# A change to a kernel

A Trainium2 kernel in raw Bass. Each change is traced through the code before it is run; then its result is given, and at the end why.

## The inputs

From the reference program:

~~~python
D_MODEL = 2048
BATCH = 1
SEQ = 256
DEPTH = 1
GMLP_WIDTH = 1024
GMLP_GROUPS = 8
GMLP_GROUP_DIM = GMLP_WIDTH // GMLP_GROUPS
CHUNK = 128
ATTN_HEADS = 8
HEAD_DIM = 128
ATTN_WIDTH = ATTN_HEADS * HEAD_DIM
Q_LORA_RANK = 512
IDX_HEADS = 16
IDX_HEAD_DIM = 64
IDX_ROPE_DIM = 32
INDEX_TOPK = 256
QUERY_BLOCK = 128
ROPE_THETA = 10000.0
FFN_HIDDEN = -(-8 * D_MODEL // (3 * 256)) * 256
N_MOD = 6
NORM_EPS = 1e-6
COL_UV = 0
COL_QLAT = COL_UV + 2 * GMLP_WIDTH
COL_K = COL_QLAT + Q_LORA_RANK
COL_V = COL_K + ATTN_WIDTH
COL_KIDX = COL_V + ATTN_WIDTH
COL_IDXW = COL_KIDX + IDX_HEAD_DIM
COL_GATE = COL_IDXW + IDX_HEADS
IN_COLS = COL_GATE + 2 * D_MODEL
DEPTH_2 = 2
N_A_LAYERS = DEPTH_2 // 2
N_B_LAYERS = DEPTH_2 - N_A_LAYERS
RMS_EPS = 1e-6
E_A = D_MODEL
POOL_WINDOWS = (2, 4, 8, 16)
N_POOL_GROUPS = len(POOL_WINDOWS)
POOL_GROUP_DIM = E_A // N_POOL_GROUPS
HEADS_PER_GROUP = D_MODEL // HEAD_DIM
DILATED_PAIRS = ((128, 1), (512, 4), (2048, 16))
NEG_INF = -1e30
def setup_inputs(seed=0):
    out = dict(first_inputs(seed))
    for name, value in second_inputs(seed + 1).items():
        if name != "x":
            out[name + "_2"] = value
    return out
def setup_inputs(seed=0):
    import zlib
    import numpy as np
    out = dict(_drawn_inputs(seed))
    spreads = {}
    factors = {'gmlp_ln_b': 8.0, 'kidx_ln_b': 5.438, 'norm_kv_2': 3.58, 'norm_b_2': 3.432}
    for name, (base, spread) in spreads.items():
        noise = np.random.default_rng([zlib.crc32(name.encode()), seed]).standard_normal(out[name].shape)
        drawn = base * np.exp(spread * noise) if base else spread * noise
        out[name] = __import__('jax').numpy.asarray(drawn.astype(out[name].dtype))
    for name, factor in factors.items():
        out[name] = (out[name] * factor).astype(out[name].dtype)
    return out
~~~

## The kernel

This version passes the check below. Parts that the changes do not touch are left out, as marked.

~~~python
from contextlib import ExitStack, contextmanager
import numpy as np
import concourse.bass as bass
from concourse import mybir
F32 = mybir.dt.float32
F32R = mybir.dt.float32r
BF16 = mybir.dt.bfloat16
ALU = mybir.AluOpType
ACT = mybir.ActivationFunctionType
AX_X = mybir.AxisListType.X
P = 128
TT = 2
T = TT * P
D = 2048
KD = D // P
N = 512
UNIT = 1024
RING = 4
# ... lines 19 to 29 left out
EPS = 1e-6
# ... lines 31 to 53 left out
HALF_TILES = KD // 2
# ... lines 55 to 63 left out
MERGE0, OUT0, FFN0 = GATES0 + 64, GATES0 + 96, GATES0 + 128
# ... lines 65 to 72 left out
LATE = spaced(GATES0 + 20, 44, 44) + spaced(MERGE0, 32, 30) + spaced(OUT0, 24, 22) + spaced(FFN0 + 8, 128, 32)
# ... lines 74 to 81 left out
START_SLOTS, LATE_SLOTS = 6, 4
RING_LATE = (LATE_WIDE - 2) * KD
assert LATE[RING_LATE - 1] < FFN0 <= LATE[RING_LATE]
MODS = {unit: 1 for unit in LATE[RING_LATE:]}
LATE_SUMS = [LATE[b * KD + KD - 1] + 3 * half for b in range(LATE_WIDE) for half in range(2)]
# ... lines 87 to 91 left out
TILES_BEFORE_MERGE = TILES_BEFORE_GATES + 8
TILES_BEFORE_OUT = TILES_BEFORE_MERGE + 8
TILES_BEFORE_DOWN = TILES_BEFORE_OUT + 4 + 2 * FT
# ... lines 95 to 105 left out
class Counts:
    def __init__(self):
        self.n, self.turn, self.steps = {}, None, {}
    def at(self, name, div=1):
        n = self.n.get(name, 0) // div
        step = self.steps.get(name, 0)
        if self.turn is None or not step:
# ... lines 113 to 115 left out
    def up(self, name, k=1, div=1):
        self.n[name] = self.n.get(name, 0) + k
        return self.at(name, div)
    def slot(self, name, ring):
        assert self.turn is None or self.steps.get(name, 0) % ring == 0, name
        return self.n.get(name, 0) % ring
    @contextmanager
    def loop(self, engine, turns, **steps):
# ... lines 124 to 129 left out
        done = {k: v - first.get(k, 0) for k, v in self.n.items() if v != first.get(k, 0)}
        assert done == steps, (done, steps)
        for k, s in steps.items():
            self.n[k] = first.get(k, 0) + turns * s
def two_blocks(nc, x_in, fm_in, row_in, table_in, mask1_in, mask2_in, pool_in, ws_in, kidx_in,
               wa, wb, wc, out):
    with ExitStack() as ctx:
        def sem(name):
            return ctx.enter_context(nc.semaphore(name))
        top = [nc.sbuf_base + 127 & ~127]
        def sb(name, shape, dt=F32, at=None):
            size = int(np.prod(shape[1:])) * (2 if dt == BF16 else 4)
            if at is None:
                at = top[0] + 31 & ~31
                top[0] = at + size
            return nc.alloc_sbuf_tensor_at(name, shape, dt, offset=at)
        raw = sb("raw", [P, RING, UNIT])
        hi = sb("hi", [P, RING, UNIT], F32R)
        lo = sb("lo", [P, RING, UNIT], F32R)
        x_at = top[0]
        x = sb("x", [P, TT, D])
        tok_at = top[0]
        tok = sb("tok", [P, 2, TT, N])
        junk_x = sb("junk_x", [P, TT, D], BF16, at=tok_at)
        junk = sb("junk", [P, TT, N], BF16)
# ... lines 155 to 165 left out
        ssqp = sb("ssqp", [P, TT, 4])
        var = sb("var", [P, TT])
        std = sb("std", [P, TT])
        rstd = sb("rstd", [P, TT])
        rstd2 = sb("rstd2", [P, TT])
        stats = sb("stats", [P, TT, 2, 6])
        mv = sb("mv", [P, TT, 2])
        nmax = sb("nmax", [P, TT])
# ... lines 174 to 179 stand in the diff
        Hl = sb("Hl", [P, KD, T], F32R)
        free = top[0]
        KB = 1024
        kT = sb("kT", [P, HEADS1, T], at=free)
        k_part = sb("k_part", [P, 2, TT, N], at=free + 16 * KB)
        v = sb("v", [P, TT, GW], at=free + 8 * KB)
        qT = sb("qT", [P, HEADS1, T], at=free + 16 * KB)
        qidxT = sb("qidxT", [P, IH // 2, T], at=free + 24 * KB)
        O1 = sb("O1", [P, TT, GW], at=free + 24 * KB)
        mergedh = sb("mergedh", [P, KD, T], F32R, at=free)
        mergedl = sb("mergedl", [P, KD, T], F32R, at=free + 16 * KB)
        sg_at = free + 32 * KB
        sg = sb("sg", [P, TT, 2 * D], at=sg_at)
        xn = sb("xn", [P, TT, D], at=sg_at)
# ... lines 194 to 200 left out
        mix = sb("mix", [P, TT, D], at=sg_at)
# ... lines 202 to 204 left out
        gm1 = sb("gm1", [P, D], at=sg_at + 16 * KB)
# ... lines 206 to 225 left out
        z = sb("z", [P, TT, D], at=x_at)
# ... lines 227 to 233 left out
        fmix = sb("fmix", [P, TT, D], at=h_at)
        gm2 = sb("gm2", [P, D], at=h_at + 16 * KB)
# ... lines 236 to 247 left out
        v2 = sb("v2", [P, TT, D], at=free + 16 * KB)
        nf = sb("nf", [P, D], at=free)
        xg = sb("xg", [P, TT, 3 * N], at=free + 16 * KB)
        top[0] = free + 64 * KB
        O2 = sb("O2", [P, TT, D])
# ... lines 253 to 261 left out
        acc = ctx.enter_context(nc.psum_tensor("acc", [P, 4, N], F32))
# ... lines 263 to 266 left out
        x_loaded = sem("x_loaded")
# ... lines 268 to 271 left out
        raw_loaded = [sem(f"raw_loaded{i}") for i in range(RING)]
# ... lines 273 to 283 left out
        unit_used = sem("unit_used")
        acc_free = [sem(f"acc_free{i}") for i in range(4)]
# ... lines 286 to 289 left out
        tr_copy = sem("tr_copy")
        keys_rotated = sem("keys_rotated")
        key_blocks = sem("key_blocks")
        keys_moved = sem("keys_moved")
        queries_rotated = sem("queries_rotated")
        query_blocks = sem("query_blocks")
# ... lines 296 to 301 stand in the diff
        hid_split = sem("hid_split")
        u_turned = sem("u_turned")
        u_taken = sem("u_taken")
        pool_split = sem("pool_split")
        uv_summed = sem("uv_summed")
        z_ready = sem("z_ready")
# ... lines 308 to 339 left out
        x2_ready = sem("x2_ready")
# ... lines 341 to 345 left out
        half_done = sem("half_done")
        half_squared = sem("half_squared")
        half_std = sem("half_std")
# ... lines 349 to 354 left out
        def cols(start, n):
            return bass.ds(start, n) if not isinstance(start, int) else slice(start, start + n)
        def vec(name, k, n=1):
            return fm[:, cols(k + FM[name], n)]
# ... lines 359 to 368 left out
        blocks_out = sgt[:].rearrange("p a (j m) -> p (a j) m", j=2)
# ... lines 370 to 375 left out
        def _(sp):
            sp.dma_start(fm[:], fm_in).then_inc(fm_loaded, 16)
            c = Counts()
            def load(src):
                s = c.slot("unit", RING)
                unit = c.n.get("unit", 0)
                if RING <= unit < RING + FIRST_UNITS:
                    sp.wait_ge(unit_used, unit + 1)
                elif unit >= RING:
                    sp.wait_ge(unit_split, c.at("unit") - (RING - 1))
# ... lines 386 to 395 left out
            def load_late(i):
                if i == 0:
                    sp.wait_ge(unit_used, RING + Q3B + 2)
# ... lines 399 to 403 left out
            def stream(w, first, units):
                turns = (units - first) // RING
                with c.loop(sp, turns, unit=RING) as turn:
                    for j in range(RING):
                        load(w[bass.ds(turn * RING + (first + j), 1)].rearrange("a p n -> (a p) n"))
                for i in range(first + turns * RING, units):
# ... lines 410 to 419 left out
            for unit in range(FIRST_UNITS, FFN0):
# ... lines 421 to 425 left out
            stream(wa, RING_MODS + FFN0, STREAM)
# ... lines 427 to 434 left out
        def _(pool):
# ... lines 436 to 449 left out
            pool.tensor_tensor(kn[:], kn[:], both(1), ALU.add).then_inc(kn_step, 1)
# ... lines 451 to 458 left out
            pool.tensor_tensor(kd[:, :, 0:IROPE], kd[:, :, 0:IROPE], kr[:], ALU.add).then_inc(kn_step, 1)
# ... lines 460 to 485 left out
        def _(act):
            c = Counts()
            def split(units, n_wide=UNIT):
                for _ in range(units):
                    n = 4 * 80 if c.n.get("unit", 0) in NARROW else n_wide
                    c.up("raw", MODS.get(c.n.get("unit", 0), 0))
                    r, s = c.slot("raw", RING), c.slot("unit", RING)
                    act.wait_ge(raw_loaded[r], c.at("raw", RING) * 16 + 16)
                    c.up("raw")
                    act.wait_ge(unit_used, c.at("unit") + 1)
                    act.activation(hi[:, s, 0:n], raw[:, r, 0:n], ACT.Copy).then_inc(hi_ready, 1)
                    c.up("unit")
            def split_to(unit, n=UNIT):
                split(unit - c.n.get("unit", 0), n)
            def tile_done(ahead=RING):
                act.wait_ge(unit_used, c.at("unit") + (RING - ahead))
            def root():
                act.wait_ge(var_ready, c.up("var"))
                act.activation(std[:], var[:], ACT.Sqrt).then_inc(std_ready, 1)
            def take_hi(dst, k, b, gain=None, last=True):
                if gain is None:
                    ins = act.activation(dst[:, cols(k, 2), :], tb[:, b, :].rearrange("p (k t) -> p k t", k=2), ACT.Copy)
                else:
                    for j in range(2):
                        ins = act.activation(dst[:, cols(k + j, 1), :], tb[:, b:b + 1, j * T:(j + 1) * T], ACT.Copy,
                                             scale=gain(j))
# ... lines 512 to 522 left out
            def read_out(dst_of, pair, func=ACT.Copy, scaled=False):
                for tt in range(TT):
                    ins = act.activation(dst_of(tt), acc[:, 2 * pair + tt, :], func,
                                         scale=rstd[:, tt:tt + 1] if scaled else 1.0)
                    ins.then_inc(acc_free[2 * pair + tt], 1)
            def square_tile(pair, col):
                tile_done(3)
                for tt in range(TT):
                    act.activation(junk[:, tt, :], acc[:, 2 * pair + tt, :], ACT.Square,
                                   accum_out=ssqp[:, tt, cols(col, 1)]).then_inc(evac, 1)
            def half_root(tt, base):
                act.wait_ge(half_squared, c.at("squared"))
                act.wait_ge(base_ready, base)
                act.activation(std[:, tt:tt + 1], ssqp[:, tt, 3:4], ACT.Sqrt, scale=1.0 / D, bias=var[:, tt:tt + 1])\
                    .then_inc(half_std, 1)
            def load_root():
                act.activation(best8[:, 0, 0:1], ones[:], ACT.Sqrt)
            def chunk(i):
                return slice(i * N, (i + 1) * N)
            def store_gate(i):
# ... lines 543 to 545 left out
                act.sem_inc(tb_free[2], 1)
# ... lines 547 to 557 left out
            def finished(unit):
                act.wait_ge(unit_used, RING + unit + 1)
            def put_by(part):
                finished(4 if part == 0 else 2 + 2 * part + 1)
                for tt in range(TT):
                    b = 2 * (part % 2) + tt
                    act.activation(part_at(part, tt), acc[:, b, :], ACT.Copy).then_inc(acc_free[b], 1)
# ... lines 565 to 588 left out
            for tt in range(TT):
                act.wait_ge(x_tile[tt], 16)
                ins = act.activation(xn[:, tt, :], x[:, tt, :], ACT.Square, accum_out=ssq[:, tt:tt + 1])
# ... lines 592 to 594 left out
            for n in (slice(0, D // 2), slice(D // 2, D)):
                for tt in range(TT):
                    act.activation(xn[:, tt, n], x[:, tt, n], ACT.Copy, scale=rstd[:, tt:tt + 1]).then_inc(start_normed, 1)
# ... lines 598 to 606 left out
            split_to(RING)
# ... lines 608 to 631 left out
            for tt in range(TT):
                ins = act.activation(junk[:, tt, :], tb[:, tt, :], ACT.Square, accum_out=ssq[:, tt:tt + 1])
# ... lines 634 to 682 left out
            for upto in range(GATES0 + 10, MERGE0 + 6):
# ... lines 684 to 687 left out
                if since_exp == 0 and 0 <= exp_of < HEADS1:
                    for tt, at in ((0, slice(T, T + P)), (1, slice(0, T))):
                        act.wait_ge(att_ready, c.up("att"))
                        ins = act.activation(att1[:, at], att1[:, at], ACT.Exp, bias=nmax[:, tt:tt + 1],
                                             accum_out=esum[:, tt:tt + 1])
# ... lines 693 to 702 left out
                if since == 0 and n >= 0:
                    finished(GATES0 + 8 * n + 7)
                    read_out(lambda tt: sg[:, tt, n * N:(n + 1) * N], n % 2, ACT.Sigmoid)
            for j in range(4):
                if j == 2:
                    split_to(MERGE0 + 25)
                    store_gate(0)
# ... lines 710 to 747 stand in the diff
            def take_scaled(k):
                act.wait_ge(tr_split, c.up("split"))
                for j in range(2):
# ... lines 751 to 756 stand in the diff
            assert c.n["split"] == TURNED_BEFORE_FFN
            act.wait_ge(tr_split, c.up("split"))
            scaled_hi(0, 0, 0).then_inc(first_hi, 1)
            act.wait_ge(tr_split, c.up("split"))
            act.wait_ge(first_scaled, 1)
            scaled_hi(1, 1, 0).then_inc(tr_hi, 1)
            for k in (1, 2):
                take_scaled(k)
            act.wait_ge(half_rstd, c.up("rstd", 2 * TT))
            scale_x(2)
# ... lines 767 to 769 left out
            scale_x(3)
# ... lines 771 to 773 left out
            def hidden_hi(n, turned):
                act.wait_ge(hid_turned, turned)
                for tt in range(TT):
                    act.activation(hidh[:, cols(n * 4, 4), tt * P:(tt + 1) * P].rearrange("p k (i t) -> p k i t", i=4),
                                   turned_half(tt), ACT.Copy).then_inc(hid_hi, 1)
            def hidden(n, turned):
# ... lines 780 to 782 left out
                read_out(lambda tt: sgt[:, tt, :], 0, ACT.Silu)
            split_to(FFN0 + 12)
            tile_done()
            read_out(lambda tt: sgt[:, tt, :], 0, ACT.Silu)
# ... lines 787 to 802 left out
            split(FK // 2 - RING)
            base = c.up("base")
            for tt in range(TT):
                if tt == 0:
                    act.wait_ge(half_done, c.up("half"))
                else:
                    tile_done(1)
                act.activation(junk[:, tt, :], acc[:, 2 + tt, :], ACT.Square, accum_out=ssqp[:, tt, 3:4]).then_inc(half_squared, 1)
                c.up("squared")
                half_root(tt, base)
                split(1)
            c.up("rstd", TT)
# ... lines 815 to 817 left out
            def square_half(i, tt):
                n = slice(i * D // 2, (i + 1) * D // 2)
                ins = act.activation(junk_x[:, tt, n], x[:, tt, n], ACT.Square, accum_out=ssqp[:, tt, i:i + 1])
# ... lines 821 to 824 left out
            for kt in range(2):
                act.wait_ge(tr_split, c.up("split"))
                act.activation(Hh[:, kt, :], tb[:, kt, 0:T], ACT.Copy, scale=vec("norm_a", kt)).then_inc(first_normed, 1)
# ... lines 828 to 839 left out
            act.wait_ge(rstd_ready, c.at("var"))
            def pooled_group(g, first=8):
# ... lines 842 to 852 left out
                read_out(lambda tt: sgt[:, tt, :], 1, ACT.Silu, scaled=True)
# ... lines 854 to 860 left out
            with c.loop(act, 2, unit=16, raw=16, split=4, acc0=1, acc1=1) as i:
                for e in range(2):
                    split(7)
                    n = c.up(f"acc{e}")
                    for tt in range(TT):
                        act.wait_ge(acc_free[2 * e + tt], n + 1)
                        act.activation(x[:, tt, cols((i * 2 + e) * N, N)], tok[:, e, tt, :], ACT.Copy)
                        ins = act.activation(junk[:, tt, :], tok[:, e, tt, :], ACT.Square, accum_out=ssqp[:, tt, cols(i * 2 + e, 1)])
# ... lines 869 to 878 left out
            act.wait_ge(rstd_ready, c.at("var"))
            def token_order(dst, src, done):
                for tt in range(TT):
                    at = slice(tt * P, (tt + 1) * P)
                    act.activation(dst[:, :, at].rearrange("p k (i t) -> p k i t", i=4), src[:, :, at].rearrange("p i (k t) -> p k i t", k=4),
                                   ACT.Copy).then_inc(done, 1)
# ... lines 885 to 899 left out
            def exponents(head):
                split_to(SCORES_AT[head] + 5)
                for tt, at in ((1, slice(0, NG * T)), (0, slice(NG * T, NG * (T + P)))):
                    act.wait_ge(att_ready, c.up("att"))
                    ins = act.activation(att2[:, at], att2[:, at], ACT.Exp, bias=nmax[:, tt:tt + 1],
                                         accum_out=esum[:, tt:tt + 1])
# ... lines 906 to 953 left out
            for i in range(3):
                split(8)
                n = c.up(f"acc{i % 2}")
                for tt in range(TT):
                    act.wait_ge(acc_free[2 * (i % 2) + tt], n + 1)
# ... lines 959 to 964 left out
            base = c.up("base")
            for tt in range(TT):
                act.wait_ge(acc_free[2 + tt], n + 1)
                act.activation(junk[:, tt, :], x[:, tt, 3 * N:], ACT.Square, accum_out=ssqp[:, tt, 3:4]).then_inc(half_squared, 1)
                c.up("squared")
                half_root(tt, base)
                act.wait_ge(half_rstd, c.up("rstd"))
# ... lines 972 to 977 left out
        def _(dve):
            c = Counts()
            def chain(ins):
                ins.then_inc(dve_chain, 1)
                dve.wait_ge(dve_chain, c.up("chain"))
            def split(units, n_wide=UNIT):
                for _ in range(units):
                    n = 4 * 80 if c.n.get("unit", 0) in NARROW else n_wide
                    if c.n.get("unit", 0) in TAKES:
                        add_up_block()
                    for q, kt in START_AT.get(c.n.get("unit", 0), ()):
                        start_unit(q, kt)
                    if c.n.get("unit", 0) in LATE:
                        late_unit(LATE.index(c.n["unit"]))
                    r, s = c.slot("raw", RING), c.slot("unit", RING)
                    dve.wait_ge(hi_ready, c.up("unit"))
                    dve.tensor_tensor(lo[:, s, 0:n], raw[:, r, 0:n], hi[:, s, 0:n].bitcast(F32), ALU.subtract)\
                        .then_inc(unit_split, 1)
                    c.up("raw")
            def split_to(unit, n=UNIT):
                split(unit - c.n.get("unit", 0), n)
            def tile_done(ahead=RING):
                dve.wait_ge(unit_used, c.at("unit") + (RING - ahead))
            def late_unit(i):
# ... lines 1002 to 1016 left out
                else:
                    s = c.slot("raw", RING)
                    dve.wait_ge(raw_loaded[s], c.at("raw", RING) * 16 + 16)
# ... lines 1020 to 1029 left out
            def add_up_block():
                dve.wait_ge(mod_read, c.at("took") + (SUMS + 2 + 1))
                dve.tensor_reduce(modfm[:, cols(c.at("took") * 4 + START_BLOCKS * 4, 4)],
                                  tb[:, 3, :].rearrange("p (q s) -> p q s", q=4), AX_X, ALU.add).then_inc(mod_taken, 1)
# ... lines 1034 to 1039 left out
            def inverse_root():
                dve.wait_ge(std_ready, c.up("std"))
                dve.reciprocal(rstd[:], std[:]).then_inc(rstd_ready, 1)
                dve.wait_ge(rstd_ready, c.n["std"])
            def rms(n):
                dve.tensor_scalar(var[:], ssq[:], 1.0 / n, EPS, ALU.mult, ALU.add).then_inc(var_ready, 1)
                inverse_root()
            def half_inverse(dst, tt):
                dve.wait_ge(half_std, c.up("half_std"))
                dve.reciprocal(dst[:, tt:tt + 1], std[:, tt:tt + 1]).then_inc(half_rstd, 1)
                dve.wait_ge(half_rstd, c.n["half_std"])
            def base_of(tt):
                chain(dve.tensor_reduce(ssq[:, tt], ssqp[:, tt, 0:3], AX_X, ALU.add))
                dve.tensor_scalar(var[:, tt], ssq[:, tt], 1.0 / D, EPS, ALU.mult, ALU.add).then_inc(base_ready, 1)
            def chunk(i):
                return slice(i * N, (i + 1) * N)
# ... lines 1056 to 1068 left out
            def rotate(pair, dst, heads, dim, half, cos, sin, width=N, src=None, done=tok_ready):
# ... lines 1070 to 1072 left out
                for tt in range(TT):
# ... lines 1074 to 1081 left out
                    if src is None:
                        ins.then_inc(acc_free[2 * pair + tt], 1)
# ... lines 1084 to 1088 left out
                ins.then_inc(done, 1)
            def turn_blocks(out_of, done):
                for tt in range(TT):
                    ins = dve.transpose(out_of(tt), tok[:, 0, tt, :].rearrange("p (k j c) -> p j k c", k=4, j=4))
                ins.then_inc(done, 1)
# ... lines 1094 to 1109 left out
            def masked_scores(att, parts, tokens):
                for dst, scores, mask, free in parts:
                    ins = dve.scalar_tensor_tensor(dst, scores, SCALE, mask, ALU.mult, ALU.add)
                    if free is not None:
                        ins.then_inc(free, 1)
                    else:
                        chain(ins)
                for i, (tt, at) in enumerate(tokens):
                    ins = dve.tensor_reduce(nmax[:, tt:tt + 1], att[:, at], AX_X, ALU.max, negate=True)
                    ins.then_inc(att_ready, 1)
                    dve.wait_ge(att_ready, c.up("att"))
            def start_unit(q, kt):
# ... lines 1122 to 1132 left out
                else:
                    ins = dve.scalar_tensor_tensor(dst, start_raw[s][:], vec("c", kt), dst, ALU.mult, ALU.add)
                ins.then_inc(mod_used, 1)
            def start_rows(m):
                half, s = m // HALF_TILES, m % START_SLOTS
                dst = macc[:, 0, half * N:(half + 1) * N]
                first = m == (0, HALF_TILES + 1)[half]
# ... lines 1140 to 1145 left out
                else:
                    ins = dve.scalar_tensor_tensor(dst, start_raw[s][:, 0:N], vec("c", kt), dst, ALU.mult, ALU.add)
                chain(ins)
                dve.scalar_tensor_tensor(dst, start_raw[s][:, N:], vec("c", kt + 1), dst, ALU.mult, ALU.add).then_inc(mod_used, 1)
            h_now = sgt[:].rearrange("p t (k n) -> p (t k) n", k=2)
            def start_input(q):
                dve.wait_ge(mod_read, 2 + q + 2)
                m, k = q * 8, q * 4
                dve.tensor_tensor(modfm[:, m:m + 8], tb[:, 3, m:m + 8], vec("b_mod", m, 8), ALU.add).then_inc(mod_taken, 1)
                dve.wait_ge(mod_taken, q + 2)
                dve.scalar_tensor_tensor(fA[:, k:k + 4], modfm[:, m:m + 4], 1.0, vec("g_pre_mix", k, 4),
                                         ALU.add, ALU.mult).then_inc(fa_ready, 1)
            def pair_of(i):
                return lambda ap: ap.rearrange("p (s k) -> p s k", s=2)[:, :, 2 * i:2 * i + 2]
            def start_base(i):
                pair = pair_of(i)
                dve.wait_ge(mod_summed, i + 1)
                dve.tensor_tensor(pair(modfm[:, 0:8]), pair(tb[:, 3, BASE_COLS:BASE_COLS + 8]), pair(vec("b_mod", 0, 8)), ALU.add)                    .then_inc(mod_based, 1)
            def start_pair_input(i):
                k = 2 * i
                pair = pair_of(i)
                dve.wait_ge(mod_based, i + 1)
                dve.wait_ge(mod_read, 2 + i + 1)
                ins = dve.tensor_tensor(pair(modfm[:, 0:8]), pair(tb[:, 3, 0:8]), pair(modfm[:, 0:8]), ALU.add)
                ins.then_inc(mod_taken, 1)
                dve.wait_ge(mod_taken, i + 1)
                dve.scalar_tensor_tensor(fA[:, k:k + 2], modfm[:, k:k + 2], 1.0, vec("g_pre_mix", k, 2),
                                         ALU.add, ALU.mult).then_inc(fa_ready, 1)
                dve.wait_ge(fa_ready, i + 1)
            def start_pair(i):
                k = 2 * i
                for j in range(k, k + 2):
                    ins = dve.tensor_scalar(h_now[:, j, :], xnT[:, j, :], fA[:, j:j + 1], modfm[:, 4 + j:5 + j], ALU.mult, ALU.add)
                chain(ins)
# ... lines 1180 to 1187 left out
            for m in range(HALF_TILES):
                if m not in START_PE:
                    start_rows(m)
                if m == 0:
                    dve.wait_ge(ssq_ready, c.up("ssq"))
                    rms(D)
# ... lines 1194 to 1207 left out
            split_to(RING)
            start_pair_input(1)
            start_pair(1)
            def add_part(q, part, pair, last):
                dve.wait_ge(unit_used, RING + last + 1)
                for tt in range(TT):
                    dve.wait_ge(acc_free[2 * (part % 2) + tt], part // 2 + 2)
                    dve.tensor_tensor(part_at(part, tt), acc[:, 2 * pair + tt, :], part_at(part, tt), ALU.add)                        .then_inc(acc_free[2 * pair + tt], 1)
# ... lines 1216 to 1219 left out
            for q in range(1, QUARTERS - 1):
                for part in range(PARTS):
                    split_to(min(q * PHASE + 2 * part + 7, (q + 1) * PHASE - 1))
                    if part == PARTS - 2:
                        start_input(q + 1)
                        split_to((q + 1) * PHASE)
                        start_lo(q + 1)
                    if part == PARTS - 1:
                        split_to((q + 1) * PHASE + 2)
# ... lines 1229 to 1234 stand in the diff
                dve.tensor_scalar(tok[:, 0, tt, :], tb[:, tt, :], rstd[:, tt:tt + 1], None, ALU.mult)\
                    .then_inc(tb_free[tt], 1)
            split_to(K3B + 1)
            add_part(QUARTERS - 1, 0, 0, K3 + 1)
            for tt in range(TT):
                dve.wait_ge(acc_free[tt], (QUARTERS - 1) * PARTS // 2 + 2)
            rotate(None, lambda tt: tok[:, 1, tt, :], 4, HD, HD // 2, ropeC, ropeS, src=lambda tt: part_at(0, tt))
# ... lines 1242 to 1253 left out
            for tt in range(TT):
                dve.wait_ge(acc_free[tt], (QUARTERS - 1) * PARTS // 2 + 3)
# ... lines 1256 to 1266 left out
            def add_uv(part):
                last = UV3 + 4 * (part - 4) + 1
                add_part(QUARTERS - 1, part, 1, last)
                dve.wait_ge(acc_free[3], TILES_BEFORE_GATES // 2 - 4 + part - 3 + 1)
                dve.sem_inc(uv_summed, 1)
# ... lines 1272 to 1275 left out
            keys = (slice(T, T + P), slice(0, T))
            dve.wait_ge(kidx_ready, 1)
            for i in range(IH):
# ... lines 1279 to 1289 left out
                else:
                    ins = dve.scalar_tensor_tensor(score[:, keys[tt]], rl[:, tt, 0:w], weight(0), score[:, keys[tt]],
                                                   ALU.mult, ALU.add)
                chain(ins)
                dve.scalar_tensor_tensor(score[:, keys[tt]], rl[:, tt, w:2 * w], weight(1), score[:, keys[tt]],
                                         ALU.mult, ALU.add).then_inc(relu_read, 1)
# ... lines 1296 to 1302 left out
            chain(ins)
            split_to(GATES0 + 11)
            for tt in range(TT):
                ins = dve.scalar_tensor_tensor(z[:, tt, 0:GW], z[:, tt, 0:GW], rstd[:, tt:tt + 1], ln_b[:], ALU.mult, ALU.add)
            ins.then_inc(v_normed, 1)
            def gate_u(first):
                for g in range(first, first + 4):
# ... lines 1310 to 1313 left out
                    ins = dve.scalar_tensor_tensor(ug, tb[:, b, (g % 2) * T:(g % 2 + 1) * T].rearrange("p (t d) -> p t d", t=TT),
                                                   vec("b_s", g), ug, ALU.add, ALU.mult)
# ... lines 1316 to 1318 left out
            diagonal = (slice(T, T + P), slice(P, T))
            for tt in range(TT):
                ins = dve.tensor_tensor(score[:, diagonal[tt]], score[:, diagonal[tt]], mask1[:], ALU.add)
            chain(ins)
            left = score
            for r in range(TOPK // 8):
# ... lines 1325 to 1330 left out
                chain(ins)
                for tt in range(TT):
                    ins = dve.match_replace(work[:, keys[tt]], best8[:, tt, :], left[:, keys[tt]], TAKEN)
                chain(ins)
# ... lines 1335 to 1337 left out
            chain(dve.tensor_scalar(selb[:], work[:], TAKEN, -BIG, ALU.not_equal, ALU.mult))
            for tt in range(TT):
                ins = dve.tensor_tensor(selb[:, diagonal[tt]], selb[:, diagonal[tt]], mask1[:], ALU.add)
            def attended(head):
                dve.wait_ge(o_ready, c.up("o"))
                for tt in range(TT):
                    ins = dve.tensor_scalar(O1[:, tt, cols(head * HD, HD)], tb[:, 2, tt * P:(tt + 1) * P],
                                            resum[:, tt:tt + 1], None, ALU.mult)
                ins.then_inc(tb_free[2], 1)
            for head in range(HEADS1 + 1):
# ... lines 1348 to 1356 left out
                if head < HEADS1:
                    split_to(HEAD_AT[head] + 8)
                    dve.wait_ge(exp_ready, c.up("exp"))
                    chain(dve.reciprocal(resum[:], esum[:]))
# ... lines 1361 to 1364 left out
            def merge_a(j):
                split_to(MERGE0 + 8 * j + 7)
                tile_done(3)
                for tt in range(TT):
                    dve.tensor_tensor(tok[:, j % 2, tt, :], acc[:, tt, :], sg[:, tt, cols(j * N, N)], ALU.mult)\
                        .then_inc(acc_free[tt], 1)
            def merge_b(j):
                split_to(MERGE0 + 8 * j + 11)
                tile_done(3)
                for tt in range(TT):
                    dve.tensor_tensor(sgt[:, tt, :], acc[:, 2 + tt, :], sg[:, tt, cols(j * N + D, N)], ALU.mult)\
                        .then_inc(acc_free[2 + tt], 1)
                for tt in range(TT):
                    dve.wait_ge(acc_free[2 + tt], j + (TILES_BEFORE_MERGE // 2 + 2))
                    ins = dve.tensor_tensor(tok[:, j % 2, tt, :], tok[:, j % 2, tt, :], sgt[:, tt, :], ALU.add)
                ins.then_inc(tok_ready, 1)
                split_to(MERGE0 + 8 * j + 14)
                take_lo_tile(mergedl, mergedh, j * 4)
            for k in range(2):
                split_to(MERGE0 + k + 5)
                dve.wait_ge(tr_hi, c.up("hi"))
                take_lo(Hl, Hh, 12 + 2 * k, k)
            add_bias(GATE_M, KD)
            gated_gain(GATE_M, "g_post_mix")
# ... lines 1389 to 1400 stand in the diff
                for n in (slice(0, D // 2), slice(D // 2, D)):
                    for tt in range(TT):
                        dve.scalar_tensor_tensor(x[:, tt, n], src[:, tt, n], rstd[:, tt:tt + 1], x[:, tt, n], ALU.mult, ALU.add)\
# ... lines 1404 to 1439 stand in the diff
            def split_x(k):
                return dve.tensor_tensor(Hl[:, 2 * k:2 * k + 2, :], sgt[:, k % 2, :].rearrange("p (k t) -> p k t", k=2),
                                         Hh[:, 2 * k:2 * k + 2, :].bitcast(F32), ALU.subtract)
            dve.wait_ge(tr_split, TURNED_BEFORE_FFN + 2)
            scaled(1, 1, 0, 0).then_inc(first_scaled, 1)
            dve.wait_ge(first_hi, 1)
            chain(scaled(0, 0, 0, 0))
            dve.wait_ge(tr_hi, c.up("hi"))
# ... lines 1448 to 1453 stand in the diff
                    ins = scaled(2 * k + j, (k + 1) % 4, j * T, k)
                chain(ins)
                split_x(k).then_inc(tb_free[(k + 1) % 4], 1)
                split(1)
            def hidden_lo(n, taken):
                for tt in range(TT):
                    dve.wait_ge(hid_hi, taken + tt + 1)
                    at = slice(tt * P, (tt + 1) * P)
                    four = lambda ap: ap.rearrange("p k (i t) -> p k i t", i=4)
                    ins = dve.tensor_tensor(four(hidl[:, cols(n * 4, 4), at]), turned_half(tt),
                                            four(hidh[:, cols(n * 4, 4), at].bitcast(F32)), ALU.subtract)
                ins.then_inc(hid_split, 1)
            def hidden(units=6):
                split(units)
                tile_done(2)
                for tt in range(TT):
                    dve.tensor_tensor(tok[:, 0, tt, :], acc[:, 2 + tt, :], sgt[:, tt, :], ALU.mult).then_inc(acc_free[2 + tt], 1)
                n = c.up("hidden")
                for tt in range(TT):
                    dve.wait_ge(acc_free[2 + tt], n + (TILES_BEFORE_OUT // 2 + 3))
                turn_blocks(head_major, hid_blocks)
                split(10)
            hidden(FFN0 + 18 - c.n["unit"])
# ... lines 1477 to 1485 left out
            for t in range(3):
                split(FK // 2 - (9 if t == 0 else 0))
                gated_tile(fmix, gm2, t % 2, t * N)
            split(FK // 2 - RING + 1)
            base_of(slice(0, TT))
            c.up("half")
            def add_to(tt, n):
                dve.scalar_tensor_tensor(x[:, tt, n], fmix[:, tt, n], rstd[:, tt:tt + 1], x[:, tt, n], ALU.mult, ALU.add)\
                    .then_inc(x3_ready, 1)
            def last_chunk(tt):
                dve.tensor_tensor(fmix[:, tt, 3 * N:], acc[:, 2 + tt, :], gm2[:, 3 * N:], ALU.mult).then_inc(acc_free[2 + tt], 1)
# ... lines 1497 to 1499 left out
            half_inverse(rstd, 0)
            for i in range(2):
                add_to(0, chunk(i))
            last_chunk(0)
            add_to(0, chunk(2))
            dve.wait_ge(acc_free[2], TILES_BEFORE_DOWN // 2 + 3)
            add_to(0, chunk(3))
            split(1)
            half_inverse(rstd, 1)
            add_to(1, slice(0, 2 * P))
            add_to(1, slice(2 * P, N))
            add_to(1, chunk(1))
# ... lines 1512 to 1518 left out
            add_to(1, chunk(2))
            dve.wait_ge(acc_free[3], TILES_BEFORE_DOWN // 2 + 3)
            add_to(1, chunk(3))
# ... lines 1522 to 1527 left out
            rms(D)
            def pooled_group(g, first=8):
# ... lines 1530 to 1535 left out
                for b in range(2):
                    dve.sem_inc(tb_free[2 + b], 1)
                now = uT[:]
                for i in range(g + 1):
                    shift, then = 1 << i, sums[i % 2]
                    dve.tensor_copy(then[:, :, 0:shift], now[:, :, 0:shift])
                    chain(dve.tensor_tensor(then[:, :, shift:], now[:, :, shift:], now[:, :, 0:T - shift], ALU.add))
# ... lines 1543 to 1547 left out
                chain(dve.tensor_tensor(early, early, inverses[:, 0:window - 1].unsqueeze(1).to_broadcast([P, 4, window - 1]), ALU.mult))
                dve.tensor_tensor(early, early, uT[:, :, 0:window - 1], ALU.subtract)
                chain(dve.scalar_tensor_tensor(late, late, 1.0 / window, uT[:, :, window - 1:], ALU.mult, ALU.subtract))
                split_one()
                chain(dve.tensor_copy(ph[:], now))
# ... lines 1553 to 1557 left out
                for tt in range(TT):
                    dve.tensor_tensor(tok[:, 1, tt, :], tb[:, 2 + tt, :], sgt[:, tt, :], ALU.mult).then_inc(tb_free[2 + tt], 1)
# ... lines 1560 to 1564 left out
            with c.loop(dve, 2, unit=16, raw=16, hi=4) as i:
                for e in range(2):
# ... lines 1567 to 1569 left out
                    for tt in range(TT):
                        dve.tensor_tensor(tok[:, e, tt, :], acc[:, 2 * e + tt, :], x[:, tt, cols(t * N, N)], ALU.add)\
                            .then_inc(acc_free[2 * e + tt], 1)
# ... lines 1573 to 1598 left out
            def turn_queries(n):
                split_to(QB + 8 * n + 11)
                dve.wait_ge(unit_used, RING + QB + 8 * n + 8)
# ... lines 1602 to 1626 left out
            def attended(head):
# ... lines 1628 to 1634 left out
                else:
                    chain(ins)
                    dve.sem_inc(tb_free[2], 1)
            def gated(i):
                split_to(GATE_B + 8 * i + 12)
                for tt in range(TT):
                    dve.wait_ge(acc_free[2 * (i % 2) + tt], (TILES_BEFORE_OUT_B - 4 + i) // 2 + 2)
# ... lines 1642 to 1680 left out
            for i in range(3):
# ... lines 1682 to 1684 left out
                for tt in range(TT):
                    dve.tensor_tensor(x[:, tt, n], acc[:, 2 * (i % 2) + tt, :], x[:, tt, n], ALU.add)\
                        .then_inc(acc_free[2 * (i % 2) + tt], 1)
                dve.wait_ge(row_loaded, 6 * 16)
                for tt in range(TT):
                    dve.wait_ge(acc_free[2 * (i % 2) + tt], TILES_BEFORE_OUT_B // 2 + i // 2 + 2)
# ... lines 1691 to 1695 left out
            for tt in range(TT):
                if tt == 0:
                    dve.wait_ge(half_done, c.up("half"))
                else:
                    tile_done(0)
                dve.tensor_tensor(x[:, tt, n], acc[:, 2 + tt, :], x[:, tt, n], ALU.add).then_inc(acc_free[2 + tt], 1)
# ... lines 1702 to 1707 left out
        def _(pe):
            c = Counts()
            pe.sem_inc(unit_used, RING)
            pe.sem_inc(mod_read, 2)
            pe.sem_inc(hi_ready, FIRST_UNITS)
            pe.sem_inc(unit_split, FIRST_UNITS)
            for b in range(4):
                pe.sem_inc(acc_free[b], 1)
                pe.sem_inc(tb_free[b], 1)
            def products(dst, h, l, k, s, kts, n, first, last, remainder, between=None):
# ... lines 1718 to 1731 left out
                mm.then_inc(unit_used, 1)
            def open_tile(pair, n=N):
                for tt in range(TT):
                    pe.wait_ge(acc_free[2 * pair + tt], c.at(f"acc{pair}") + 1)
# ... lines 1736 to 1754 left out
            def tile_by_halves(h, l, pair, units):
# ... lines 1756 to 1762 left out
                for tt in range(TT):
                    for i, s, split in held:
# ... lines 1765 to 1772 left out
                        if tt == TT - 1:
                            mm.then_inc(unit_used, 1)
                    if tt == 0:
                        mm.then_inc(half_done, 1)
            def keep_warm(bank, n, h, l):
                for _ in range(n):
                    pe.matmul(acc[:, bank, :], h[:, 0, 0:P], l[:, 0:2, :].rearrange("p k t -> p (k t)"), start=True, stop=True)
            def read_out(pair):
                for tt in range(TT):
                    pe.wait_ge(acc_free[2 * pair + tt], c.at(f"acc{pair}") + 1)
# ... lines 1783 to 1788 left out
            def transpose_pair(src, b, done):
# ... lines 1790 to 1793 left out
                ins.then_inc(done, 1)
# ... lines 1795 to 1828 left out
            def sum_rows(m):
                half, s = m // HALF_TILES, m % START_SLOTS
# ... lines 1831 to 1837 left out
            def sum_half(half):
                pe.wait_ge(mod_used, start_used((half + 1) * HALF_TILES))
# ... lines 1840 to 1859 left out
            def index_unit(q):
# ... lines 1861 to 1870 left out
                mm.then_inc(unit_used, 1)
# ... lines 1872 to 1887 left out
            def unsplit_unit(dst):
# ... lines 1889 to 1896 left out
                mm.then_inc(unit_used, 1)
# ... lines 1898 to 1987 left out
            def output(head):
                taken(1)
                fill(2)
                vh = lambda tt: v[:, tt, cols(head * HD, HD)]
# ... lines 1992 to 2027 left out
            for j in range(1, 4):
                tile(Hh, Hl, 0, 4, after={2: lambda: turned((j - 1) % 2, tr_split)})
                tile(Hh, Hl, 1, 4, k=8, after={0: lambda: gate_rows_out(0)} if j == 2 else {})
            hooks = {2: lambda: turned(1, tr_split)}
            for t in range(3):
                tile(mergedh, mergedl, t % 2, 8, before={6: split_now} if t == 0 else {}, after=hooks if t == 0 else {})
# ... lines 2034 to 2040 stand in the diff
                if k < 4:
                    pe.wait_ge(xn_ready, 3 if k < 2 else 4)
                else:
                    pe.wait_ge(xs_ready, 1 if k < 6 else 2)
                b = (k + 1) % 4
                transpose_pair(lambda tt, j: mix[:, tt, (2 * k + j) * P:(2 * k + j + 1) * P], b, tr_split)
                split_by.append((tb_free[b], c.at(f"tb{b}") + 1))
            pe.wait_ge(xn_ready, 3)
            for k in range(2):
                fill(k)
                for tt in range(TT):
                    ins = pe.transpose(tb[:, k, tt * P:(tt + 1) * P], mix[:, tt, k * P:(k + 1) * P], ident[:])
# ... lines 2053 to 2056 left out
            keep_warm(0, 3, mergedh, mergedl)
# ... lines 2058 to 2077 left out
            keep_warm(0, 9, hidh, hidl)
# ... lines 2079 to 2272 left out
~~~

## The check

Each version is built for the chip and then run in the instruction-level simulator with its race detector on. The run must end, and the outputs must be finite and agree with the reference within bounds. A version can fail by a data race, a semaphore race, a deadlock, NaN or inf, wrong values, a read of memory that it has not written, or a refusal by the build. The simulator fills memory that was never written with NaN and refuses most reads of bytes that still belong to an earlier tile.

## Change 1, to the kernel above

~~~diff
--- before.py
+++ after.py
@@ -174,6 +174,13 @@
         esum = sb("esum", [P, TT])
         resum = sb("resum", [P, TT])
         best8 = sb("best8", [P, TT, 8])
+        x_mean = sb("x_mean", [P, TT])
+        floor = sb("floor", [P, TT])
+        mixsq = sb("mixsq", [P, TT, 4])
+        xmix = sb("xmix", [P, TT, 4])
+        quad = sb("quad", [P, TT])
+        cross = sb("cross", [P, TT])
+        poly = sb("poly", [P, TT])
         sgt = sb("sgt", [P, TT, N])
         h_at = top[0]
         Hh = sb("Hh", [P, KD, T], F32R)
@@ -296,6 +303,10 @@
         queries_moved = sem("queries_moved")
         keys_taken = sem("keys_taken")
         queries_taken = sem("queries_taken")
+        mix_ready = sem("mix_ready")
+        mix_squared = sem("mix_squared")
+        poly_ready = sem("poly_ready")
+        crossed = sem("crossed")
         hid_blocks = sem("hid_blocks")
         hid_turned = sem("hid_turned")
         hid_hi = sem("hid_hi")
@@ -710,38 +721,41 @@
                 split_to(MERGE0 + 8 * j + 14)
                 take_hi_tile(mergedh, j * 4)
             load_gate(gm1, 0)
+            def square_mix(i, tt):
+                act.wait_ge(mix_ready, TT * i + tt + 1)
+                act.activation(junk[:, tt, :], mix[:, tt, chunk(i)], ACT.Square, scale=D ** -0.5, accum_out=mixsq[:, tt, i:i + 1])\
+                    .then_inc(mix_squared, 1)
             for t in range(3):
                 split_to(OUT0 + 8 * t + 11)
                 square_tile(t % 2, t)
                 if t == 0:
                     load_root()
+                split_to(OUT0 + 8 * t + 13)
+                for tt in range(TT):
+                    square_mix(t, tt)
                 if t == 1:
                     split_to(OUT0 + 25)
                     act.wait_ge(mod_used, START_USED + RING_LATE)
                     act.dma_start(x[:], x_in).then_inc(x_loaded, 16)
             split_to(FFN0)
-            base = c.up("base", 3) - 3
+            base = c.up("base")
             def square_out(tt):
                 act.activation(junk[:, tt, :], acc[:, 2 + tt, :], ACT.Square, accum_out=ssqp[:, tt, 3:4]).then_inc(half_squared, 1)
                 c.up("squared")
-                half_root(tt, base + 1)
-            def square_sum(tt):
-                for i in range(4):
-                    act.wait_ge(x2_ready, c.up("x2"))
-                    act.activation(junk_x[:, tt, chunk(i)], x[:, tt, chunk(i)], ACT.Square, accum_out=ssqp[:, tt, i:i + 1])\
-                        .then_inc(half_squared, 1)
-                    c.up("squared")
+                half_root(tt, base)
+            def sum_root(tt):
+                act.wait_ge(poly_ready, tt + 1)
+                act.activation(std[:, tt:tt + 1], poly[:, tt:tt + 1], ACT.Sqrt, bias=x_mean[:, tt:tt + 1]).then_inc(half_std, 1)
             act.wait_ge(half_done, c.up("half"))
             square_out(0)
+            square_mix(3, 0)
+            sum_root(0)
             split(1)
-            square_sum(0)
             finished(FFN0 - 1)
             square_out(1)
-            half_root(0, base + 2)
-            split(1)
-            square_sum(1)
-            half_root(1, base + 3)
-            split(1)
+            square_mix(3, 1)
+            sum_root(1)
+            split(2)
             def scaled_hi(kt, b, at):
                 return act.activation(Hh[:, kt, :], tb[:, b, at:at + T], ACT.Identity, scale=fA[:, kt:kt + 1],
                                       bias=modfm[:, SHIFT_F + kt:SHIFT_F + kt + 1])
@@ -751,6 +765,7 @@
                     ins = scaled_hi(2 * k + j, (k + 1) % 4, j * T)
                 ins.then_inc(tr_hi, 1)
             def scale_x(i):
+                act.wait_ge(x2_ready, 4 + i + 1)
                 for tt in range(TT):
                     ins = act.activation(mix[:, tt, chunk(i)], x[:, tt, chunk(i)], ACT.Copy, scale=rstd2[:, tt:tt + 1])
                 ins.then_inc(xs_ready, 1)
@@ -1229,6 +1244,8 @@
                     add_part(q, part, part % 2, q * PHASE + 2 * part + 3)
             dve.wait_ge(const_in, 5 * 16)
             split_to(V3)
+            dve.tensor_copy(x_mean[:], var[:])
+            chain(dve.tensor_scalar(floor[:], var[:], -1.0, EPS, ALU.mult, ALU.add))
             dve.wait_ge(ssq_ready, c.up("ssq"))
             rms(QLAT)
             for tt in range(TT):
@@ -1389,12 +1406,15 @@
             for j in range(4):
                 merge_a(j)
                 merge_b(j)
-            def gated_tile(dst, gains, pair, col):
+            def gated_tile(dst, gains, pair, col, done=None):
                 dve.wait_ge(gate_loaded, 16 if gains is gm1 else 32)
                 for tt in range(TT):
                     dve.wait_ge(evac, c.up("evac"))
-                    dve.tensor_tensor(dst[:, tt, cols(col, N)], acc[:, 2 * pair + tt, :], gains[:, cols(col, N)], ALU.mult)\
-                        .then_inc(acc_free[2 * pair + tt], 1)
+                    ins = dve.tensor_tensor(dst[:, tt, cols(col, N)], acc[:, 2 * pair + tt, :], gains[:, cols(col, N)], ALU.mult)
+                    ins.then_inc(acc_free[2 * pair + tt], 1)
+                    if done is not None:
+                        dve.wait_ge(acc_free[2 * pair + tt], TILES_BEFORE_OUT // 2 + col // N // 2 + 2)
+                        dve.sem_inc(done, 1)
             def add_normed(src):
                 sum_squares()
                 rms(D)
@@ -1404,36 +1424,50 @@
                             .then_inc(x_ready, 1)
             for t in range(3):
                 split_to(OUT0 + 8 * t + 11)
-                gated_tile(mix, gm1, t % 2, t * N)
-            split_to(FFN0)
+                gated_tile(mix, gm1, t % 2, t * N, mix_ready)
+            def cross_sum(i, tt):
+                dve.wait_ge(mix_ready, TT * i + tt + 1)
+                if i > 0:
+                    dve.wait_ge(crossed, TT * (i - 1) + tt + 1)
+                dve.scalar_tensor_tensor(sgt[:, tt, :], mix[:, tt, chunk(i)], 2.0 / D, x[:, tt, chunk(i)], ALU.mult, ALU.mult,
+                                         accum_out=xmix[:, tt, i:i + 1]).then_inc(crossed, 1)
+            split_to(OUT0 + 29)
+            dve.wait_ge(x_loaded, 16)
+            for i in range(3):
+                for tt in range(TT):
+                    cross_sum(i, tt)
+                split(1)
             add_bias(SCALE_F, 2 * KD)
             dve.scalar_tensor_tensor(fA[:], modfm[:, SCALE_F:SCALE_F + KD], 1.0, vec("g_pre_ffn", 0, KD), ALU.add, ALU.mult)
             base_of(slice(0, TT))
-            dve.wait_ge(x_loaded, 16)
-            c.up("half")
-            def add_out(tt):
+            def add_x(tt, i):
+                dve.scalar_tensor_tensor(x[:, tt, chunk(i)], mix[:, tt, chunk(i)], rstd[:, tt:tt + 1], x[:, tt, chunk(i)],
+                                         ALU.mult, ALU.add).then_inc(x2_ready, 1)
+            def normed(tt):
                 dve.wait_ge(half_squared, c.up("squared"))
-                dve.tensor_tensor(mix[:, tt, 3 * N:], acc[:, 2 + tt, :], gm1[:, 3 * N:], ALU.mult).then_inc(acc_free[2 + tt], 1)
+                dve.tensor_tensor(mix[:, tt, chunk(3)], acc[:, 2 + tt, :], gm1[:, chunk(3)], ALU.mult).then_inc(mix_ready, 1)
+                cross_sum(3, tt)
+                dve.sem_inc(acc_free[2 + tt], 1)
                 half_inverse(rstd, tt)
-                dve.wait_ge(acc_free[2 + tt], TILES_BEFORE_OUT // 2 + 3)
-                for i in range(4):
-                    dve.scalar_tensor_tensor(x[:, tt, chunk(i)], mix[:, tt, chunk(i)], rstd[:, tt:tt + 1], x[:, tt, chunk(i)],
-                                             ALU.mult, ALU.add).then_inc(x2_ready, 1)
-            def scale_x(tt):
+                add_x(tt, 0)
+                dve.wait_ge(crossed, TT * 3 + tt + 1)
+                dve.tensor_reduce(cross[:, tt:tt + 1], xmix[:, tt, :], AX_X, ALU.add)
+                dve.wait_ge(mix_squared, TT * 3 + tt + 1)
+                chain(dve.tensor_reduce(quad[:, tt:tt + 1], mixsq[:, tt, :], AX_X, ALU.add))
+                chain(dve.scalar_tensor_tensor(poly[:, tt:tt + 1], quad[:, tt:tt + 1], rstd[:, tt:tt + 1], cross[:, tt:tt + 1], ALU.mult, ALU.add))
+                dve.tensor_scalar(poly[:, tt:tt + 1], poly[:, tt:tt + 1], rstd[:, tt:tt + 1], floor[:, tt:tt + 1], ALU.mult, ALU.max)\
+                    .then_inc(poly_ready, 1)
+                add_x(tt, 1)
                 half_inverse(rstd2, tt)
                 for i in range(2):
                     dve.tensor_scalar(mix[:, tt, chunk(i)], x[:, tt, chunk(i)], rstd2[:, tt:tt + 1], None, ALU.mult)\
                         .then_inc(xn_ready, 1)
-            def sum_x(tt):
-                dve.wait_ge(half_squared, c.up("squared", 4) - 1)
-                base_of(slice(tt, tt + 1))
-            add_out(0)
+                add_x(tt, 2)
+            c.up("half")
+            normed(0)
+            add_x(0, 3)
             split(1)
-            sum_x(0)
-            add_out(1)
-            scale_x(0)
-            sum_x(1)
-            scale_x(1)
+            normed(1)
             def scaled(kt, b, at, k):
                 return dve.tensor_scalar(sgt[:, k % 2, kt % 2 * T:(kt % 2 + 1) * T], tb[:, b, at:at + T], fA[:, kt:kt + 1],
                                          modfm[:, SHIFT_F + kt:SHIFT_F + kt + 1], ALU.mult, ALU.add)
@@ -1448,6 +1482,7 @@
             split_x(0).then_inc(tb_free[0], 1)
             dve.sem_inc(tb_free[1], 1)
             split(1)
+            add_x(1, 3)
             for k in range(1, KD // 2):
                 dve.wait_ge(tr_hi, c.up("hi"))
                 for j in range(2):
@@ -2034,7 +2069,7 @@
             assert LATE_SUMS[2 * (LATE_WIDE - 2) - 1] < FFN0 - RING
             tile_by_halves(mergedh, mergedl, 1, 8)
             read_out(0)
-            keep_warm(0, 27, mergedh, mergedl)
+            keep_warm(0, 20, mergedh, mergedl)
             pe.wait_ge(mod_taken, c.at("late") + SUMS)
             split_by = []
             def turn_x(k):
~~~

### Trace

1. The hunks in order:
 - Allocations: x_mean, floor, quad, cross, poly as [P,2]; mixsq, xmix as [P,2,4].
 - Semaphores: mix_ready, mix_squared, poly_ready, crossed.
 - ACT: square_mix added after each OUT tile; square_sum becomes sum_root (junk, mixsq, std, half_squared, half_std, base).
 - ACT scale_x now waits x2_ready 4+i+1.
 - DVE at V3: copies var to x_mean, builds floor.
 - DVE: gated_tile gets `done`; cross_sum writes sgt and xmix; add_out, sum_x and scale_x become normed and add_x.
 - DVE: add_x(1,3) moves behind split_x(0).
 - PE: keep_warm goes from 27 to 20.

2. Space and formula. Each new tensor is 8 or 32 bytes and starts on a 32-byte boundary, so growth is about 224 bytes. The total cannot be formed. The algebra: with r = rstd, mean((x+r·mix)²) = mean x² + r·(2/D)Σx·mix + r²·(1/D)Σmix². square_mix uses scale D^-0.5 inside the square, giving Σmix²/D in mixsq. cross_sum multiplies by 2.0/D. poly = (quad·r + cross)·r, then max with floor. sum_root adds x_mean, which is var = ssq/D + EPS. floor = EPS − var, so the root's argument stays near EPS or above. The values agree.

3. Is var at V3 still that of x? rms(D) at m == 0 writes it, and the next printed writer is rms(QLAT), directly behind the new lines. Some lines between are left out; no printed one writes var there. `chain(...)` on floor also covers the earlier copy on the in-order DVE, before rms(QLAT) overwrites var. x is reloaded from x_in, so the mean square belongs to the same data.

4. mix_ready. gated_tile for t=0 waits acc_free[0/1] at TILES_BEFORE_OUT//2+2. Start value 1, half of the earlier tiles, plus this one: equal. t=1 (pair 1): +2. t=2 (pair 0, second use): +3, equal. Only then does `dve.sem_inc(done, 1)` fire, so the sequencer increment follows completion of the write. Values run 1..6, then the tensor_tensor increments in normed give 7 and 8. Readers wait 2i+tt+1: 1, 2 for i=0; 3, 4 for i=1; 7, 8 for i=3. They match.

5. Can ACT and DVE block each other in OUT? At t=0, ACT splits to OUT0+11, squares (evac), splits to OUT0+13, then waits mix_ready 1. Unit OUT0+12 needs unit OUT0+8 used, which lies in the next tile on the other pair, and its raw load needs DVE splits only through OUT0+8. From ACT, DVE needs hi through OUT0+10, evac and gate_loaded before it gates, and ACT issues that load before the loop. No cycle. At t=1, ACT gets mix_ready 4, splits to OUT0+25, waits mod_used and issues the x load. DVE passes the late units on its way to split_to(OUT0+27). The spaced slots of OUT0 end within 24 units, and the assert places LATE[RING_LATE-1] before FFN0. At t=2, ACT is at OUT0+29 and has already issued the load when DVE waits x_loaded. DVE's three split(1) then reach OUT0+32 = FFN0, and ACT's split_to(FFN0) follows square_mix(2,·), which needs mix_ready 5 and 6, already given.

6. junk on ACT. square_mix(t,tt) overwrites what square_tile wrote: evac to DVE to mix_ready orders that pair. Before the next square_tile, ACT waits unit_used on units whose hi it produced after the square, an ordering through DVE and PE. square_mix(3,tt) waits mix_ready 7+tt, which DVE gives only after half_squared of square_out(tt). This closes.

7. sgt as cross_sum's output. merge_b's use is DVE's own, and its product goes to tok. merge_b still fills sgt at j=3, after store_gate(0) at j=2, so that helper cannot sensibly be holding it. Repeats wait `crossed, TT*(i-1)+tt+1`: (1,0) waits 1, (3,1) waits 6. Before scaled() writes sgt, normed has waited crossed 7 and 8. The accumulator outputs land in xmix columns 0..3, all written before the reduce, which waits crossed 7 for tt=0 and 8 for tt=1. The Trainium skill's Vector page treats an op that writes its accumulator as a main instruction and an accumulator read; it does not say whether scalar_tensor_tensor accepts one. All operands are fp32 SBUF from partition 0.

8. normed(0) by hand. half_squared 1 comes from square_out(0). The tensor_tensor reads acc bank 2 and writes mix chunk 3, giving mix_ready 7. cross_sum(3,0) waits 7, so the later `dve.sem_inc(acc_free[2 + tt], 1)` releases the bank after its read; the total stays one per tile. half_inverse takes half_std 1. add_x(0,0) reads rstd after the half_rstd wait. mix_squared 7 comes from ACT's seventh square (2 per t, then (3,0)). Two chains cover cross, quad and poly, as the skill's Vector page asks for same-engine reads. poly_ready 1 frees sum_root(0), which gives half_std 2; DVE takes it for rstd2. std column 0 is overwritten only after DVE read it, since poly follows that wait. normed(1) repeats with 2, 8, 3, 8, 2, 4. ACT's order half_root, sum_root, half_root, sum_root gives the same order.

9. Does tensor_scalar read x chunk 1 too early after add_x(tt,1)? The rstd2 reciprocal stands behind add_x(tt,1), and its half_rstd wait covers both. Overwriting mix chunks 0 and 1 is ordered against ACT's squares by mix_squared 7 or 8. No race.

10. Counts after removal. half_squared falls by 8 on both sides (2 left: square_out, normed). base_ready becomes one; ACT takes `c.up("base")` = 1, and the next base is 2 on both. half_rstd still reaches 4, as `c.up("rstd", 2 * TT)` requires. Splits past FFN0: ACT 1+2, formerly 1+1+1; DVE 1 before the scaled block as before.

11. x2_ready order: (0,0),(0,1),(0,2),(0,3),(1,0),(1,1),(1,2),(1,3) give 1..8. scale_x(2) waits 7 and scale_x(3) waits 8, exactly chunk 2 and chunk 3 of both tiles, so ACT's overwrite of mix also follows add_x's read. Can add_x(1,3) hang? It needs tr_split of the first two turns, first_hi, one tr_hi, and split(1), whose hi ACT made earlier. Before scale_x(3), the printed ACT waits need k=1,2 turns in banks 2 and 3 and xn_ready 4, all earlier. Three ACT lines between scale_x(2) and scale_x(3) are left out; turn k=3 would reuse bank 0, freed by split_x(0), which precedes add_x(1,3). No printed cycle.

12. PE. xn_ready keeps its old order, (tile 0: 1, 2; tile 1: 3, 4), so turn_x's 3 and 4 still mean chunks 0 and 1. keep_warm follows read_out(0), which waits for bank 0's release; fewer dummy matmuls change no data.

13. Forecast: no fault was found. The riskiest access is cross_sum's write of sgt with its accumulator, closed by the crossed waits; the next is scale_x's overwrite of mix, closed by x2_ready 7 and 8. What remains is whether the builder accepts accum_out on that DVE operation, and the left-out ACT lines. The version should pass.

Verdict before the run: it passes the check (chance of passing: 83 in 100).

### Result

The version passed the check. It also gave the right result on a Trainium2 chip.

## Why change 1 passed

A near version failed with a data race:

~~~text
PsumBankConflict: PSUM bank conflict (core 0): Activation READ(acc) and the earlier DVE READ(acc) both use PSUM bank 2, partitions 0-31, and nothing orders them: the earlier instruction is DVE instruction #734 and engine Activation is only synchronized with DVE instructions through #729.
Prior Instruction I-6668 : DVE TensorTensor wait:S[half_done]>=1 out=[dt.float32@mix_105_set+1536:[[4096, 128], [1, 512]]] in=[dt.float32@acc_set+1024:[[2048, 128], [1, 512]], dt.float32@gm1_108_set+1536:[[2048, 128], [1, 512]]] op=AluOpType.mult  update:S[mix_ready]++1
[cut]
~~~

From that version to this one:

~~~diff
--- before.py
+++ after.py
@@ -1445,7 +1445,7 @@
                                          ALU.mult, ALU.add).then_inc(x2_ready, 1)
             def normed(tt):
+                dve.wait_ge(half_squared, c.up("squared"))
                 dve.tensor_tensor(mix[:, tt, chunk(3)], acc[:, 2 + tt, :], gm1[:, chunk(3)], ALU.mult).then_inc(mix_ready, 1)
                 cross_sum(3, tt)
-                dve.wait_ge(half_squared, c.up("squared"))
                 dve.sem_inc(acc_free[2 + tt], 1)
                 half_inverse(rstd, tt)
@@ -1464,9 +1464,8 @@
                         .then_inc(xn_ready, 1)
                 add_x(tt, 2)
-            dve.wait_ge(half_done, c.up("half"))
+            c.up("half")
             normed(0)
             add_x(0, 3)
             split(1)
-            dve.wait_ge(unit_used, RING + FFN0)
             normed(1)
             def scaled(kt, b, at, k):
@@ -2071,5 +2070,5 @@
             tile_by_halves(mergedh, mergedl, 1, 8)
             read_out(0)
-            keep_warm(0, 18, mergedh, mergedl)
+            keep_warm(0, 20, mergedh, mergedl)
             pe.wait_ge(mod_taken, c.at("late") + SUMS)
             split_by = []
~~~

The place that breaks most easily is PSUM bank 2 after the last OUT tile, where ACT squares `acc[:, 2 + tt, :]` and DVE multiplies the same bank by gm1. In this version `normed` opens with `dve.wait_ge(half_squared, c.up("squared"))`, and `square_out` increments half_squared on the Square itself. DVE's read therefore starts only after ACT's read has completed, for each tt.

The near version let `normed(0)` begin on half_done, which PE's matmul raises: the message shows DVE #734 with `wait:S[half_done]>=1`, writing mix and incrementing mix_ready. ACT's `square_out(0)` also follows half_done, so both engines read bank 2 with no order between them; the message says Activation is synchronized with DVE only through #729. Its half_squared wait stood after `cross_sum(3, tt)`, too late for the multiply. For the second tile, bank 3, the near version used a unit_used wait in the same way; a conflict there is likely but not run.

The deciding rule comes from the message and from the Trainium skill's PSUM page: two engines on one bank and quadrant at once collide, reads against reads included. The release of the bank is kept by `dve.sem_inc(acc_free[2 + tt], 1)`, which stands behind cross_sum's wait on mix_ready.

The trace in hindsight. The forecast was right. Steps 6 and 8 decided it: both state that DVE's multiply follows half_squared from `square_out`, though step 6 used this only for junk and step 8 only in a walk of the counts; neither named the bank conflict it prevents. Step 13 ranked "cross_sum's write of sgt" as riskiest, while the near version broke on bank 2.

The recounts hold: mix_ready ends at 8, half_squared falls by 8, half_rstd reaches 4, x2_ready runs 1 to 8.

The pass settles, for the build, the accum_out doubt of steps 7 and 13. Step 11 left three unprinted ACT lines open, step 3 rested on unprinted lines about var, and step 7's "cannot sensibly be holding it" was a guess about store_gate; the run shows no fault from them.

To carry over. When a change reorders how two engines read the same PSUM bank and quadrant, check that the later reader is ordered after the other reader's instruction, for example by a wait on a semaphore which that instruction raises, and not only after the matmul that filled the bank.
